# A change to a kernel

A Trainium2 kernel in raw Bass. Each change is traced through the code before it is run; then its result is given, and at the end why.

## The inputs

From the reference program:

~~~python
D_MODEL = 1024
BATCH = 1
SEQ = 256
DEPTH = 2
HG_HEADS = 4
HG_DIM = 128
HG_WIDTH = HG_HEADS * HG_DIM
HG_CHUNK = 64
AT_HEADS = 4
AT_DIM = 64
AT_WIDTH = AT_HEADS * AT_DIM
MOBA_BLOCK = 256
MOBA_TOPK = 3
MOBA_QBLOCK = 64
REL_BUCKETS = 32
REL_MAX_DIST = 1024
CV_GROUPS = 4
CV_WIDTH = CV_GROUPS * 64
CV_KERNEL = 3
D_MIX = HG_WIDTH + AT_WIDTH + CV_WIDTH
D_IN = 4 * HG_WIDTH + 3 * AT_WIDTH + 3 * CV_WIDTH
D_FF = 2816
EPS = 1e-6
kernel_name = 'hybrid_hgrn2_moba_shortconv'
_drawn_inputs = setup_inputs
def setup_inputs(seed: int = 0) -> dict:
    key = jax.random.key(seed)
    ks = jax.random.split(key, 16)
    f32 = jnp.float32
    def nrm(k, shape, fan_in):
        return jax.random.normal(k, shape, f32) * (fan_in ** -0.5)
    return {
        'x': jax.random.normal(ks[0], (BATCH, SEQ, D_MODEL), f32),
        'norm_w': 1.0 + 0.05 * jax.random.normal(ks[1], (DEPTH, 6, D_MODEL), f32),
        'ffn1_wg': nrm(ks[2], (DEPTH, D_MODEL, D_FF), D_MODEL),
        'ffn1_wu': nrm(ks[3], (DEPTH, D_MODEL, D_FF), D_MODEL),
        'ffn1_wd': nrm(ks[4], (DEPTH, D_FF, D_MODEL), D_FF),
        'mix_w_in': nrm(ks[5], (DEPTH, D_MODEL, D_IN), D_MODEL),
        'mix_w_out': nrm(ks[6], (DEPTH, D_MIX, D_MODEL), D_MIX),
        'hg_lb': jax.random.normal(ks[7], (DEPTH, HG_WIDTH), f32),
        'hg_norm_w': 1.0 + 0.05 * jax.random.normal(ks[8], (DEPTH, HG_DIM), f32),
        'conv_w': nrm(ks[9], (DEPTH, CV_KERNEL, CV_WIDTH), CV_KERNEL),
        'ffn2_wg': nrm(ks[10], (DEPTH, D_MODEL, D_FF), D_MODEL),
        'ffn2_wu': nrm(ks[11], (DEPTH, D_MODEL, D_FF), D_MODEL),
        'ffn2_wd': nrm(ks[12], (DEPTH, D_FF, D_MODEL), D_FF),
        'rel_bias': 0.5 * jax.random.normal(ks[13], (REL_BUCKETS, AT_HEADS), f32),
    }
def setup_inputs(seed=0):
    import zlib
    import numpy as np
    out = dict(_drawn_inputs(seed))
    spreads = {}
    factors = {}
    for name, (base, spread) in spreads.items():
        noise = np.random.default_rng([zlib.crc32(name.encode()), seed]).standard_normal(out[name].shape)
        drawn = base * np.exp(spread * noise) if base else spread * noise
        out[name] = __import__('jax').numpy.asarray(drawn.astype(out[name].dtype))
    for name, factor in factors.items():
        out[name] = (out[name] * factor).astype(out[name].dtype)
    return out
~~~

## The kernel

This version passes the check below. Parts that the changes do not touch are left out, as marked.

~~~python
from contextlib import ExitStack
import math
import concourse.bass as bass
from concourse import mybir
LAYERS, SEQ, DM, DFF = 2, 256, 1024, 2816
P = 128
TILES = SEQ // P
KT = DM // P
HG_HEADS, AT_HEADS, AT_DIM = 4, 4, 64
HG_WIDTH, AT_WIDTH, CV_WIDTH, TAPS = HG_HEADS * P, AT_HEADS * AT_DIM, 256, 3
BUCKETS, MAX_DIST = 32, 1024
EPS = 1e-6
NORMS = 6
SUB_FACTOR = (0.5, 1.0, 0.5)
FT = DFF // P
RING = 6
HALF = 512
FFN_UNITS = 3 * FT
W_IN_BLOCKS = {"hq": 0, "hf": 4, "hi": 8, "hg": 12, "aq": 16, "ak": 18, "av": 20, "cb": 22, "cc": 24, "ch": 26}
PAIRS = [("hi", 0), ("hi", 2), ("hf", 0), ("hf", 2), ("hq", 0), ("hq", 2), ("aq", 0), ("ak", 0), ("av", 0),
         ("cc", 0), ("ch", 0), ("cb", 0), ("hg", 0), ("hg", 2)]
OUT_ORDER = [6, 7, 4, 5, 0, 1, 2, 3]
NPAIR = len(PAIRS)
MIX_UNITS = 2 * NPAIR + KT
UNITS = 2 * FFN_UNITS + MIX_UNITS
FFN_BASE = [0, FFN_UNITS + MIX_UNITS]
MIX_BASE = FFN_UNITS
LEAD = 5
LEVELS = [64, 32, 16, 8, 4, 2, 1]
NLV = len(LEVELS)
FIRST_LEVEL_STEP = 5
FROM = 2
MASKED = -1e30
ACT_STEPS, DVE_STEPS, POOL_STEPS = 15, 117, 12
E_MAX = 2.0 ** 60
def bucket(dist):
    dist = max(dist, 0)
    exact = BUCKETS // 2
    if dist < exact:
        return dist
    return min(BUCKETS - 1, exact + int(math.log(dist / exact) / math.log(MAX_DIST / exact) * (BUCKETS - exact)))
class Count:
    def __init__(self, semaphore, *rounds):
        self.semaphore, self.rounds, self.n, self.loops = semaphore, rounds, 0, []
    def enter(self, register):
        self.loops.append((register, self.n))
    def leave(self, times):
        each = self.rounds[len(self.loops) - 1]
        _, before = self.loops.pop()
        assert self.n - before == each, (self.n - before, each)
        self.n = before + each * times
    def done(self, instruction):
        instruction.then_inc(self.semaphore, 1)
        self.n += 1
    def wait(self, engine):
        value = self.n
        for (register, _), each in zip(self.loops, self.rounds):
            value = register * each + value
        engine.wait_ge(self.semaphore, value)
def trunk(nc, x_in, norm_w, f1_wg, f1_wu, f1_wd, w_in, w_out, hg_lb, hg_nw, conv_w,
          f2_wg, f2_wu, f2_wd, rel_bias, dist_onehot, out, bias_scratch):
    f32, f32r, u32, i32 = mybir.dt.float32, mybir.dt.float32r, mybir.dt.uint32, mybir.dt.int32
    ALU, ACT, AX = mybir.AluOpType, mybir.ActivationFunctionType, mybir.AxisListType
    ffn_w = [(f1_wg, f1_wu, f1_wd), (f2_wg, f2_wu, f2_wd)]
    with ExitStack() as ctx:
        def sb(name, shape, dt=f32):
            return ctx.enter_context(nc.sbuf_tensor(name, shape, dt))
        def sem(name):
            return ctx.enter_context(nc.semaphore(name))
# ... lines 70 to 72 left out
        nw = sb("nw", [P, 3, DM])
        xT = sb("xT", [P, 2, KT, SEQ], f32r)
        hT = sb("hT", [P, 2, 2, SEQ], f32r)
        mixT = sb("mixT", [P, 2, KT, SEQ], f32r)
        ident = sb("ident", [P, P])
        ones = sb("ones", [P, P])
# ... lines 79 to 96 left out
        Q = sb("Q", [P, HG_HEADS, SEQ])
        B = sb("B", [P, HG_HEADS, SEQ])
        K = sb("K", [P, HG_HEADS, SEQ])
        D = sb("D", [P, HG_HEADS, SEQ])
        KL = sb("KL", [P, HG_HEADS, SEQ])
        QL = sb("QL", [P, HALF])
        S = sb("S", [P, HG_HEADS * TILES, P])
        S10 = sb("S10", [P, HG_HEADS, P])
        V = sb("V", [P, TILES, HG_WIDTH])
        G = sb("G", [P, HG_HEADS, SEQ])
        AQ = sb("AQ", [P, 2, SEQ])
        KZ = sb("KZ", [P, AT_HEADS, SEQ])
        AV = sb("AV", [P, TILES, AT_WIDTH])
        PA = sb("PA", [P, AT_HEADS, P])
        PB = sb("PB", [P, AT_HEADS, SEQ])
        PTA = sb("PTA", [P, AT_HEADS, P])
        PTB = sb("PTB", [P, 2, AT_HEADS, P])
        C = sb("C", [P, 2, SEQ])
        U = sb("U", [P, 2, SEQ + 2])
        Y = sb("Y", [P, 2, SEQ])
# ... lines 117 to 124 left out
        def level_exponents(engine, m, half):
            at = slice(half * HALF, (half + 1) * HALF)
            v = flat(B)[:, at].rearrange("p (g n) -> p g n", n=2 * m)
            return engine.tensor_tensor(flat(D)[:, at].rearrange("p (g n) -> p g n", n=2 * m), v,
                                        v[:, :, m - 1:m].broadcast_to([P, HALF // (2 * m), 2 * m]), ALU.subtract)
        hidden_of = lambda g: mixT[:, :, 0, :] if g == FT - 1 else hT[:, g % 2, :, :]
        ff = [flat(K)[:, 0:HALF], flat(K)[:, HALF:2 * HALF]]
        Z = ctx.enter_context(nc.psum_tensor("Z", [P, 2, HALF], f32))
        ACC = ctx.enter_context(nc.psum_tensor("ACC", [P, 4, HALF], f32))
        AUX = ctx.enter_context(nc.psum_tensor("AUX", [P, 2, HALF], f32))
# ... lines 135 to 148 left out
        exponents, decays, level_in, level_ps, level_out, k_ready, own_ps, own_out, b_ready, pool_exponents = (
            sem("exponents"), sem("decays"), sem("level_in"), sem("level_ps"), sem("level_out"), sem("k_ready"), sem("own_ps"), sem("own_out"), sem("b_ready"),
            sem("pool_exponents"))
        qk_ps, logits, probs, pnorm, pT_ps, pT, at_ps = (
            sem("qk_ps"), sem("logits"), sem("probs"), sem("pnorm"), sem("pT_ps"), sem("pT"), sem("at_ps"))
        gate_tanh, gate_done, conv_in, mix_f, mix_hi, mix_lo = (
            sem("gate_tanh"), sem("gate_done"), sem("conv_in"), sem("mix_f"), sem("mix_hi"), sem("mix_lo"))
        o_ps, o_sq, ss_ps, o_rs, out_done = sem("o_ps"), sem("o_sq"), sem("ss_ps"), sem("o_rs"), sem("out_done")
        block = ctx.enter_context(nc.Block())
        @block.sync
        def _(sp):
            def load(layer, u, src, more=0, rounds=0, slots=1):
                if u < RING and rounds == 0:
                    sp.wait_ge(split_done, layer * (UNITS + u - RING + 1) + FROM)
                else:
                    if slots:
                        sp.wait_ge(split_done, layer * UNITS + more + (u - RING + slots) + FROM)
                sp.dma_start(raw[:, u % RING, :].rearrange("p (k n) -> p k n", n=src.shape[-1]), src)\
                  .then_inc(raw_loaded[u % RING], 16)
            def cols(w, layer, c):
                n = w.shape[2]
                return bass.AP(tensor=w.tensor, offset=sp.snap(layer * (w.shape[1] * n) + c),
                               ap=[[n, P], [P * n, KT], [1, P]])
            def rows(w, layer, r):
                n = w.shape[2]
                return bass.AP(tensor=w.tensor, offset=sp.snap(layer * (w.shape[1] * n) + r * n),
                               ap=[[n, P], [P * n, 1], [1, n]])
            sp.dma_start(onehot[:, :], dist_onehot).then_inc(onehot_loaded, 16)
            sp.dma_start(relb[:, :], rel_bias).then_inc(onehot_loaded, 16)
            with sp.Fori(0, LAYERS) as layer:
# ... lines 179 to 200 left out
                for i, start in enumerate(starts[:-1]):
                    load(layer, MIX_BASE + i, cols(w_in, layer, start) if i < 2 * NPAIR else rows(w_out, layer, start),
                         slots=0 if start == 0 else 2 if starts[i + 1] == 0 else 1)
                ffn(1)
# ... lines 205 to 211 left out
            def link(ins):
                chain.done(ins)
                chain.wait(pool)
            def norm_load(i, layer):
                row = norm_w[bass.ds(layer, 1), i:i + 1, :].rearrange("a b n -> (a b) n")
                pool.dma_start(nw[:, i % 3, :], row.broadcast_to([P, DM])).then_inc(nw_loaded[i % 3], 16)
            def norm_used(i, layer):
                pool.wait_ge(x_done if i % 2 else xn_ready, layer * NORMS + 2 * (i // 2) + 2 + FROM)
            def inverse_rms(i, layer, factor):
                for t in range(TILES):
                    pool.wait_ge(sq_ready, layer * 18 + 6 * (i // 2) + (2 * t + 4 if i % 2 else t + 1))
                    v, eps = st[:, t, 2:3], EPS / factor ** 2
                    link(pool.tensor_scalar(v, st[:, t, 0:1], st[:, t, 1:2], eps, ALU.add, ALU.add) if i % 2 else
                         pool.tensor_scalar(v, st[:, t, 0:1], eps, None, ALU.add))
                    pool.tensor_tensor(st[:, t, 3:4], v, minus_half[:, :], ALU.pow).then_inc(rms_ready, 1)
# ... lines 227 to 284 left out
        def _(act):
# ... lines 286 to 296 left out
            with act.Fori(0, LAYERS) as layer:
                chain.enter(layer)
                def U_(u, more=0):
                    return layer * UNITS + more + u
                def split(u, more=0, rounds=0):
                    act.wait_ge(raw_loaded[u % RING], (layer * (UNITS // RING) + rounds + (u // RING + 1)) * 16)
                    act.wait_ge(unit_used, (layer * UNITS if u < RING else U_(u - RING + 1, more)) + FROM)
                    act.activation(wsp[:, u % RING, 0, :], raw[:, u % RING, :], ACT.Copy).then_inc(hi_done, 1)
                def squares(src, t, i=0, factor=1.0):
                    act.activation(junk[t][:, i * HALF:i * HALF + src.shape[-1]], src, ACT.Square, scale=DM ** -0.5 / factor,
                                   accum_out=st[:, t, i:i + 1])\
                       .then_inc(sq_ready, 1)
                def pre(s, fills):
# ... lines 310 to 312 left out
                    for u in fills[0]:
                        split(u)
                    for t in range(TILES):
                        for h in range(2):
                            act.wait_ge(xpose_done, layer * 12 + 4 * s + 2 * t + h + 1)
                            act.activation(xT[:, 0, 4 * h:4 * h + 4, t * P:(t + 1) * P],
                                           AUX[:, h, :].rearrange("p (k n) -> p k n", k=4), ACT.Copy)\
                               .then_inc(xhi_done, 1)
                        for u in fills[1 + t]:
                            split(u)
                def post(s):
                    for t in range(TILES):
                        if t == 0:
                            act.wait_ge(acc_ready, layer * 3 + s + 1)
                        else:
                            act.wait_ge(unit_used, U_((FFN_UNITS, FFN_BASE[1], UNITS)[s]) + FROM)
                        squares(ACC[:, 2 * t, :], t, 0, SUB_FACTOR[s])
                        act.wait_ge(scaled, layer * 12 + 4 * s + 2 * t + 1)
                        squares(ACC[:, 2 * t + 1, :], t, 1, SUB_FACTOR[s])
                def ffn(f):
                    base = FFN_BASE[f]
                    def gate(g, more=0):
                        used = 2 if g == 0 else 3 * g if g == FT - 1 else 3 * g + 1
                        act.wait_ge(unit_used, U_(base + used, more) + FROM)
                        act.activation(ff[g % 2][:, 0:SEQ], Z[:, g % 2, 0:SEQ], ACT.Tanh, scale=0.5)\
                           .then_inc(tanh_ready, 1)
                    for g in range(2):
                        gate(g)
                        for i in range(3):
                            split(base + LEAD + 3 * g + i)
                    with act.Fori(0, (FT - 4) // 2) as j:
                        for g in range(2, 4):
                            gate(g, j * RING)
                            for i in range(3):
                                split(base + LEAD + 3 * g + i, j * RING, j)
                    last = FT - 2
                    gate(last)
                    split(base + FFN_UNITS - 1)
                    if f == 0:
                        split(base + FFN_UNITS)
                    gate(last + 1)
                    if f == 0:
                        for i in range(1, LEAD - 1):
                            split(base + FFN_UNITS + i)
                def mixer():
                    base = MIX_BASE
                    def evac(p, dst, src):
                        act.activation(dst, src, ACT.Copy).then_inc(z_evac, 1)
                    for q in range(NPAIR + KT // 2):
                        split(base + LEAD + 2 * q)
                        if q < NPAIR:
                            if q == 0:
                                act.wait_ge(start_ps, layer + 1)
                            else:
                                act.wait_ge(unit_used, U_(base + 2 * q + 2) + FROM)
                            z = Z[:, q % 2, :]
                            name, first = PAIRS[q]
                            two = z.rearrange("p (h t) -> p h t", h=2)
                            if name == "hf":
                                act.activation(K[:, first:first + 2, :], two, ACT.Exp, scale=-1.0).then_inc(z_evac, 1)
                            elif name == "hq":
                                evac(q, Q[:, first:first + 2, :], two)
                            elif name == "aq":
                                evac(q, AQ[:, :, :], two)
                            elif name == "ak":
                                chain.done(act.activation(KZ[0:AT_DIM, 0:4:2, :], two[0:AT_DIM, :, :], ACT.Copy))
                                evac(q, KZ[AT_DIM:P, 1:4:2, :], two[AT_DIM:P, :, :])
                            elif name == "av":
                                evac(q, AV[:, :, :], two)
                            elif name == "hi":
                                evac(q, V[:, q, :], z)
                            elif name == "hg":
                                act.activation(G[:, first:first + 2, :], two, ACT.Tanh, scale=0.5)\
                                   .then_inc(gate_tanh, 1)
                            elif name == "cc":
                                evac(q, C[:, :, :], two)
                        if q == 3:
                            split(base + LEAD + 2 * q + 1)
                            act.wait_ge(e_clamped, layer + 1)
                            chain.done(act.activation(flat(D), flat(K), ACT.Ln, bias=1.0))
                            for h in range(HG_HEADS):
                                chain.done(act.activation(B[:, h, :], K[:, h, :], ACT.Ln, bias=1.0,
                                                          scale=lb[:, h:h + 1]))
                            chain.wait(act)
                            act.activation(flat(KL), flat(D), ACT.Exp, scale=-1.0).then_inc(logs_ready, 1)
                        n = q - FIRST_LEVEL_STEP
                        if 0 <= n <= NLV:
                            act.wait_ge(exponents, layer * (NLV + 1) + n + 1)
                            if n < NLV:
                                act.wait_ge(pool_exponents, layer * NLV + n + 1)
                            if n < NLV:
                                v = flat(D).rearrange("p (g q m) -> p g q m", q=2, m=LEVELS[n])
                                chain.done(act.activation(v[:, :, 0, :], v[:, :, 0, :], ACT.Exp, scale=-1.0))
                                act.activation(v[:, :, 1, :], v[:, :, 1, :], ACT.Exp).then_inc(decays, 1)
                            else:
                                chain.done(act.activation(D[:, :, 0:P], D[:, :, 0:P], ACT.Exp, scale=-1.0))
                                act.activation(D[:, :, P:SEQ], B[:, :, P:SEQ], ACT.Exp).then_inc(decays, 1)
                        if q == 11:
                            act.wait_ge(pT_ps, layer + 1)
                            act.activation(PTA[:, :, :], AUX[:, 0, :].rearrange("p (h t) -> p h t", h=4), ACT.Copy)\
                               .then_inc(pT, 1)
                            act.activation(PTB[:, :, :, :].rearrange("p a h t -> p a (h t)"), ACC[:, 2:4, :], ACT.Copy)\
                               .then_inc(pT, 1)
                        if q == 13:
                            act.wait_ge(at_ps, layer + 1)
                            act.activation(mixT[:, 0, 4:6, :], AUX[:, 1, :].rearrange("p (a t) -> p a t", a=2),
                                           ACT.Copy).then_inc(mix_hi, 1)
                        if q != 3 and q < NPAIR + KT // 2 - 1:
                            split(base + LEAD + 2 * q + 1)
                        if q == 8:
                            act.wait_ge(logits, layer + 1)
                            for h in range(AT_HEADS):
                                act.activation(PA[:, h, :], PA[:, h, :], ACT.Exp, bias=snmax[:, h:h + 1],
                                               accum_out=ssum[:, h:h + 1]).then_inc(probs, 1)
                                act.activation(PB[:, h, :], PB[:, h, :], ACT.Exp, bias=snmax[:, 4 + h:5 + h],
                                               accum_out=ssum[:, 4 + h:5 + h]).then_inc(probs, 1)
                        if q == 11:
                            act.wait_ge(mix_f, layer * 2 + 1)
                            act.activation(mixT[:, 0, 6:8, :], Y[:, :, :], ACT.Copy).then_inc(mix_hi, 1)
                        if q == NPAIR - 1:
                            act.wait_ge(o_ps, layer + 1)
                            act.activation(flat(D), AUX[:, :, :].rearrange("p a b -> p (a b)"), ACT.Square)\
                               .then_inc(o_sq, 1)
                        if q == NPAIR:
                            act.wait_ge(ss_ps, layer + 1)
                            chain.done(act.activation(flat(K), Z[:, :, :].rearrange("p a b -> p (a b)"), ACT.Ln,
                                                      bias=eps4[:, :], scale=4.0 / P))
                            chain.wait(act)
                            act.activation(flat(K), flat(K), ACT.Exp, scale=-0.5).then_inc(o_rs, 1)
                        if q == NPAIR + 1:
                            act.wait_ge(mix_f, layer * 2 + 2)
                            act.activation(mixT[:, 0, 0:4, :], Q[:, :, :], ACT.Copy).then_inc(mix_hi, 1)
                pre(0, ([0], [1], [2, 3, 4]))
                ffn(0)
                post(0)
                pre(1, ([], [MIX_BASE + LEAD - 1], []))
                mixer()
                post(1)
                pre(2, ([], [FFN_BASE[1] + LEAD - 1], []))
                ffn(1)
                post(2)
                chain.leave(LAYERS)
        @block.vector
        def _(dve):
            chain = Count(dve_chain, DVE_STEPS, 4)
            def link(ins):
                chain.done(ins)
                chain.wait(dve)
# ... lines 461 to 465 left out
            link(dve.tensor_tensor(mx, a[0], a[1], ALU.max))
            link(dve.tensor_tensor(e0, a[0], mx, ALU.subtract))
            dve.tensor_tensor(e1, a[1], mx, ALU.subtract).then_inc(lb_shifted, 1)
            dve.wait_ge(lb_exp, 1)
            link(dve.tensor_tensor(tot, e0, e1, ALU.add))
# ... lines 471 to 473 left out
            link(dve.tensor_tensor(cum, s0, s1, ALU.add))
            link(dve.tensor_tensor(lb_all[:, 0, 0:HG_HEADS], s0, s0, ALU.subtract))
            link(dve.tensor_tensor(lb_all[:, 1, 0:HG_HEADS], cum, s0, ALU.subtract))
            link(dve.tensor_scalar(lb_all[:, :, HG_HEADS:], lb_all[:, :, 0:HG_HEADS], -1.0, 1.0, ALU.mult, ALU.add))
            dve.wait_ge(brow_ps, 1)
            dve.tensor_copy(brow[:, :], AUX[0:AT_HEADS, 0, 0:3 * P]).then_inc(brow_sb, 1)
            with dve.Fori(0, LAYERS) as layer:
                chain.enter(layer)
                def U_(u, more=0):
                    return layer * UNITS + more + u
                def split(u, more=0):
                    dve.wait_ge(hi_done, U_(u + 1, more))
                    dve.tensor_tensor(wsp[:, u % RING, 1, :], raw[:, u % RING, :],
                                      wsp[:, u % RING, 0, :].bitcast(f32), ALU.subtract).then_inc(split_done, 1)
                def weights_of(i):
                    dve.wait_ge(nw_loaded[i % 3], (layer * 2 + (i // 3 + 1)) * 16)
                    return nw[:, i % 3, :]
                def inverse_rms(i, t):
                    dve.wait_ge(rms_ready, layer * 12 + 2 * i + t + 1)
                    return st[:, t, 3:4]
                def pre(s, fills):
                    w = weights_of(2 * s)
                    for t in range(TILES):
                        r = inverse_rms(2 * s, t)
                        dve.scalar_tensor_tensor(xn[t], x[:, t, :], r, w, ALU.mult, ALU.mult).then_inc(xn_ready, 1)
                        if t == 0:
                            for u in fills[0]:
                                split(u)
                    for t in range(TILES):
                        at = slice(t * P, (t + 1) * P)
                        for h in range(2):
                            dve.wait_ge(xhi_done, layer * 12 + 4 * s + 2 * t + h + 1)
                            dve.tensor_tensor(xT[:, 1, 4 * h:4 * h + 4, at],
                                              AUX[:, h, :].rearrange("p (k n) -> p k n", k=4),
                                              xT[:, 0, 4 * h:4 * h + 4, at].bitcast(f32), ALU.subtract)\
                               .then_inc(xlo_done, 1)
                        for u in fills[1 + t]:
                            split(u)
                def post(s):
                    w = weights_of(2 * s + 1)
# ... lines 514 to 528 left out
                def ffn(f):
                    base = FFN_BASE[f]
                    def hidden(g, more=0, rounds=0):
                        dve.wait_ge(tanh_ready, layer * (2 * FT) + rounds + (FT * f + g + 1))
                        e, h = ff[g % 2][:, 0:SEQ], ff[g % 2][:, SEQ:2 * SEQ]
                        link(dve.scalar_tensor_tensor(e, e, 1.0, Z[:, g % 2, 0:SEQ], ALU.add, ALU.mult))
                        link(dve.scalar_tensor_tensor(h, e, 0.5, Z[:, g % 2, SEQ:2 * SEQ], ALU.mult, ALU.mult))
                        to = hidden_of(g)
                        if 2 <= g < FT - 1:
                            dve.wait_ge(unit_used, U_(base + 4 + 3 * (g - 2) + 1, more) + FROM)
                        dve.tensor_copy(to[:, 0, :], h).then_inc(z_free, 1)
                        dve.wait_ge(z_free, layer * (2 * FT) + rounds + (FT * f + g + 1))
                        dve.tensor_tensor(to[:, 1, :], h, to[:, 0, :].bitcast(f32), ALU.subtract)\
                           .then_inc(h_ready, 1)
                    for g in range(2):
                        hidden(g)
                        for i in range(3):
                            split(base + LEAD + 3 * g + i)
                    with dve.Fori(0, (FT - 4) // 2) as j:
                        chain.enter(j)
                        for g in range(2, 4):
                            hidden(g, j * RING, j * 2)
                            for i in range(3):
                                split(base + LEAD + 3 * g + i, j * RING)
                        chain.leave((FT - 4) // 2)
                    last = FT - 2
                    hidden(last)
                    split(base + FFN_UNITS - 1)
                    if f == 0:
                        split(base + FFN_UNITS)
                    hidden(last + 1)
                    if f == 0:
                        for i in range(1, LEAD - 1):
                            split(base + FFN_UNITS + i)
                def mixer():
                    base = MIX_BASE
                    z_of = lambda q: Z[:, q % 2, :].rearrange("p (h t) -> p h t", h=2)
                    dve.wait_ge(consts_ready, 2)
                    dve.wait_ge(consts_loaded, 32)
                    chain.done(dve.tensor_copy(lb[:, :], lb_all[:, bass.ds(layer, 1), :].rearrange("p a n -> p (a n)")))
                    chain.done(dve.tensor_copy(cw[:, :], cw_all[:, bass.ds(layer, 1), :].rearrange("p a n -> p (a n)")))
                    link(dve.tensor_copy(hnw[:, :], nw_all[:, bass.ds(layer, 1)]))
                    dve.wait_ge(bias_ready, 1)
                    link(dve.memset(S[:, :, :], 0.0))
                    for q in range(NPAIR + KT // 2):
                        if q == 3:
                            dve.wait_ge(z_evac, layer * 10 + 4)
                            dve.tensor_scalar(flat(K), flat(K), E_MAX, None, ALU.min).then_inc(e_clamped, 1)
                        if q == 4:
                            dve.wait_ge(logs_ready, layer + 1)
                            chain.done(dve.tensor_tensor(flat(B), flat(B), flat(D), ALU.subtract))
                            for h in range(HG_HEADS):
                                ins = dve.scalar_tensor_tensor(K[:, h, :], K[:, h, :], lb[:, HG_HEADS + h:HG_HEADS + h + 1],
                                                               KL[:, h, :], ALU.mult, ALU.mult)
                                if h < HG_HEADS - 1:
                                    chain.done(ins)
                            ins.then_inc(k_ready, 1)
                            chain.wait(dve)
                            dve.tensor_tensor_scan(flat(B), keep[:, :, :].rearrange("p g t -> p (g t)"), flat(B),
                                                   0.0, ALU.mult, ALU.add).then_inc(b_ready, 1)
                            dve.wait_ge(b_ready, layer + 1)
                        n = q - FIRST_LEVEL_STEP
                        if 1 <= n <= NLV:
                            dve.wait_ge(level_in, layer * (NLV + 1) + n)
                        if 0 <= n < NLV:
                            m = LEVELS[n]
                            level_exponents(dve, m, 1).then_inc(exponents, 1)
                        if n == NLV:
                            dve.tensor_tensor(D[:, :, 0:P], B[:, :, 0:P],
                                              B[:, :, P - 1:P].broadcast_to([P, HG_HEADS, P]), ALU.subtract)\
                               .then_inc(exponents, 1)
                        split(base + LEAD + 2 * q)
                        if q < 5:
                            split(base + LEAD + 2 * q + 1)
                        if 0 <= n <= NLV:
                            dve.wait_ge(decays, layer * (NLV + 1) + n + 1)
                            dve.wait_ge(z_evac, layer * 10 + 6)
                            if n:
                                dve.wait_ge(level_ps, layer * (NLV + 1) + n)
                            if n < NLV:
                                by = lambda t: flat(t).rearrange("p (g q m) -> p g q m", q=2, m=LEVELS[n])
                                chain.done(dve.tensor_tensor(by(KL)[:, :, 0, :], by(K)[:, :, 0, :], by(D)[:, :, 0, :],
                                                             ALU.mult))
                                dve.tensor_tensor(QL[:, :].rearrange("p (g m) -> p g m", m=LEVELS[n]),
                                                  by(Q)[:, :, 1, :], by(D)[:, :, 1, :], ALU.mult).then_inc(level_in, 1)
                            else:
                                chain.done(dve.tensor_tensor(KL[:, :, 0:P], K[:, :, 0:P], D[:, :, 0:P], ALU.mult))
                                dve.tensor_tensor(QL[:, :].rearrange("p (g m) -> p g m", m=P),
                                                  Q[:, :, P:SEQ], D[:, :, P:SEQ], ALU.mult).then_inc(level_in, 1)
                        if 5 <= q < NPAIR + KT // 2 - 1:
                            split(base + LEAD + 2 * q + 1)
                        if q == FIRST_LEVEL_STEP + 1:
                            dve.wait_ge(own_ps, layer + 1)
                            mask = ident[:, :].bitcast(u32).rearrange("p (g t) -> p g t", g=1).broadcast_to([P, 8, P])
                            dve.memset(spare[:, 3:4], 0.0)
                            dve.copy_predicated(S[:, :, :], mask, ACC[:, 2:4, :].rearrange(
                                "p a (g t) -> p (a g) t", t=P)).then_inc(own_out, 1)
                            dve.wait_ge(own_out, layer + 1)
                        c = n - 1
                        if 0 <= c <= NLV:
                            dve.wait_ge(level_ps, layer * (NLV + 1) + c + 1)
                            if c:
                                dve.wait_ge(level_out, layer * (NLV + 1) + c)
                            if c < NLV:
                                m = LEVELS[c]
                                into = S[:, :, :].rearrange("p g (j q m) -> p g j q m", q=2, m=m)[:, :, :, 1, :]
                                mask = level_mask[:, c, :].bitcast(u32).rearrange("p (g j m) -> p g j m", g=1, m=m)\
                                    .broadcast_to([P, 8, P // (2 * m), m])
                                dve.memset(spare[:, 3:4], 0.0)
                                dve.copy_predicated(into, mask, ACC[:, c % 2, :].rearrange(
                                    "p (g j m) -> p g j m", g=8, m=m)).then_inc(level_out, 1)
                            else:
                                dve.tensor_copy(S10[:, :, :], ACC[:, NLV % 2, :].rearrange("p (h t) -> p h t", h=4))\
                                   .then_inc(level_out, 1)
                        if q == 8:
                            dve.wait_ge(qk_ps, layer + 1)
                            scale = float(AT_DIM) ** -0.5
                            chain.done(dve.scalar_tensor_tensor(
                                PA[:, :, :], AUX[:, 0, :].rearrange("p (h t) -> p h t", h=4), scale,
                                bias[:, :, P:2 * P], ALU.mult, ALU.add))
                            link(dve.scalar_tensor_tensor(
                                PB[:, :, :], ACC[:, 2:4, :].rearrange("p a (h t) -> p (a h) t", t=SEQ), scale,
                                bias[:, :, :], ALU.mult, ALU.add))
                            chain.done(dve.reduce_max(smax[:, 0:4], PA[:, :, :], AX.X))
                            link(dve.reduce_max(smax[:, 4:8], PB[:, :, :], AX.X))
                            dve.tensor_scalar(snmax[:, :], smax[:, :], -1.0, None, ALU.mult).then_inc(logits, 1)
                        if q == 9:
                            dve.wait_ge(probs, layer * 8 + 8)
                            link(dve.reciprocal(srec[:, :], ssum[:, :]))
                            chain.done(dve.tensor_tensor(PA[:, :, :], PA[:, :, :], srec[:, 0:4].rearrange(
                                "p (h a) -> p h a", a=1).broadcast_to([P, 4, P]), ALU.mult))
                            dve.tensor_tensor(PB[:, :, :], PB[:, :, :], srec[:, 4:8].rearrange(
                                "p (h a) -> p h a", a=1).broadcast_to([P, 4, SEQ]), ALU.mult).then_inc(pnorm, 1)
                        if q < NPAIR and PAIRS[q][0] == "hg":
                            first = PAIRS[q][1]
                            part = G[:, first:first + 2, :]
                            dve.wait_ge(gate_tanh, layer * 2 + first // 2 + 1)
                            dve.scalar_tensor_tensor(part, part, 1.0, z_of(q), ALU.add, ALU.mult).then_inc(gate_done, 1)
                        if q == 10:
                            dve.wait_ge(z_evac, layer * 10 + 10)
                            dve.wait_ge(unit_used, U_(base + 2 * q + 2) + FROM)
                            dve.tensor_tensor(U[:, :, 2:], z_of(q), C[:, :, :], ALU.mult).then_inc(conv_in, 1)
                            dve.wait_ge(conv_in, layer + 1)
                            tap = lambda i, c_: cw[:, 2 * i + c_:2 * i + c_ + 1]
                            for c_ in range(2):
                                chain.done(dve.tensor_scalar(Y[:, c_, :], U[:, c_, 2:], tap(2, c_), None, ALU.mult))
                            for i in (1, 0):
                                chain.wait(dve)
                                for c_ in range(2):
                                    chain.done(dve.scalar_tensor_tensor(Y[:, c_, :], U[:, c_, i:i + SEQ], tap(i, c_),
                                                                        Y[:, c_, :], ALU.mult, ALU.add))
                            chain.wait(dve)
                        if q == 11:
                            dve.wait_ge(unit_used, U_(base + 2 * q + 2) + FROM)
                            dve.tensor_tensor(Y[:, :, :], z_of(q), Y[:, :, :], ALU.mult).then_inc(mix_f, 1)
                        if q == 12:
                            dve.wait_ge(mix_hi, layer * 3 + 1)
                            dve.tensor_tensor(mixT[:, 1, 6:8, :], Y[:, :, :], mixT[:, 0, 6:8, :].bitcast(f32),
                                              ALU.subtract).then_inc(mix_lo, 1)
                        if q == NPAIR - 1:
                            dve.wait_ge(mix_hi, layer * 3 + 2)
                            dve.tensor_tensor(mixT[:, 1, 4:6, :], AUX[:, 1, :].rearrange("p (a t) -> p a t", a=2),
                                              mixT[:, 0, 4:6, :].bitcast(f32), ALU.subtract).then_inc(mix_lo, 1)
                            dve.wait_ge(gate_done, layer * 2 + 2)
                            dve.wait_ge(o_sq, layer + 1)
                            link(dve.scalar_tensor_tensor(flat(Q), AUX[:, :, :].rearrange("p a b -> p (a b)"),
                                                          hnw[:, :], flat(G), ALU.mult, ALU.mult))
                        if q == NPAIR + 1 - 1:
                            dve.wait_ge(o_rs, layer + 1)
                            dve.tensor_tensor(flat(Q), flat(Q), flat(K), ALU.mult).then_inc(mix_f, 1)
                        if q == NPAIR + 1:
                            dve.wait_ge(mix_hi, layer * 3 + 3)
                            dve.tensor_tensor(mixT[:, 1, 0:4, :], Q[:, :, :], mixT[:, 0, 0:4, :].bitcast(f32),
                                              ALU.subtract).then_inc(mix_lo, 1)
                pre(0, ([0], [1], [2, 3, 4]))
                ffn(0)
                post(0)
                pre(1, ([], [MIX_BASE + LEAD - 1], []))
                mixer()
                post(1)
                pre(2, ([], [FFN_BASE[1] + LEAD - 1], []))
                ffn(1)
                post(2)
                chain.leave(LAYERS)
        @block.tensor
        def _(pe):
            pe.wait_ge(onehot_loaded, 32)
            pe.matmul(AUX[0:AT_HEADS, 0, 0:P], relb[:, :], onehot[:, 0:P], start=True, stop=True)\
              .then_inc(unit_used, FROM)
            pe.matmul(AUX[0:AT_HEADS, 0, P:3 * P], relb[:, :], onehot[:, P:3 * P], start=True, stop=True)\
              .then_inc(brow_ps, 1)
            pe.wait_ge(consts_ready, 1)
            PRODUCTS = ((0, 0), (0, 1), (1, 0))
            with pe.Fori(0, LAYERS) as layer:
                def U_(u, more=0):
                    return layer * UNITS + more + u
                def feature_major(dst, u, more=0):
                    pe.wait_ge(split_done, U_(u + 1, more) + FROM)
                    for k in range(KT):
                        for a, b in PRODUCTS:
                            ins = pe.matmul(dst, wsp[:, u % RING, a, k * P:(k + 1) * P], xT[:, b, k, :],
                                            start=(k == 0 and a + b == 0), stop=(k == KT - 1 and a == 1))
                    ins.then_inc(unit_used, 1)
                def token_major(dst, t, u, units, ks=range(KT)):
                    pe.wait_ge(split_done, U_(u + units) + FROM)
                    s = u % RING
                    for k in ks:
                        for a, b in PRODUCTS:
                            ins = pe.matmul(dst.rearrange("p (c n) -> p c n", c=units),
                                            xT[:, b, k, t * P:(t + 1) * P], wsp[:, s:s + units, a, k * P:(k + 1) * P],
                                            start=(k == 0 and a + b == 0), stop=(k == KT - 1 and a == 1))
                    return ins
                def down_tile(left, u, t, first, last, more=0):
                    for a, b in PRODUCTS:
                        for h in range(2):
                            ins = pe.matmul(ACC[:, 2 * t + h, :], left[:, b, t * P:(t + 1) * P],
                                            wsp[:, u % RING, a, h * HALF:(h + 1) * HALF],
                                            start=(first and a + b == 0), stop=(last and a == 1))
                    return ins
                def down(left, u, first, more=0):
                    pe.wait_ge(split_done, U_(u + 1, more) + FROM)
                    down_tile(left, u, 0, first, False)
                    down_tile(left, u, 1, first, False).then_inc(unit_used, 1)
                def down_last(lefts, u, ready):
                    for i in range(2):
                        pe.wait_ge(split_done, U_(u + i + 1) + FROM)
                        if ready:
                            pe.wait_ge(*ready[i])
                        ins = down_tile(lefts[i], u + i, 0, False, i == 1)
                    ins.then_inc(acc_ready, 1)
                    for i in range(2):
                        down_tile(lefts[i], u + i, 1, False, i == 1).then_inc(unit_used, 1)
                def transposes(s, t):
                    pe.wait_ge(xn_ready, layer * NORMS + 2 * s + t + 1 + FROM)
                    for h in range(2):
                        if t:
                            pe.wait_ge(xlo_done, layer * 12 + 4 * s + h + 1)
                        for k in range(4):
                            ins = pe.transpose(AUX[:, h, k * P:(k + 1) * P],
                                               xn[t][:, (4 * h + k) * P:(4 * h + k + 1) * P], ident[:, :])
                        ins.then_inc(xpose_done, 1)
                def pre(s):
                    for t in range(TILES):
                        transposes(s, t)
                    pe.wait_ge(xlo_done, layer * 12 + 4 * s + 4)
                def pre_and_first_units(s, u):
                    transposes(s, 0)
                    pe.wait_ge(xlo_done, layer * 12 + 4 * s + 1)
                    token_major(Z[:, 0, :], 0, u, 4, range(KT // 2))
                    pe.wait_ge(xlo_done, layer * 12 + 4 * s + 2)
                    transposes(s, 1)
                    token_major(Z[:, 0, :], 0, u, 4, range(KT // 2, KT)).then_inc(start_ps, 1)
                    pe.wait_ge(xlo_done, layer * 12 + 4 * s + 4)
                    token_major(Z[:, 1, :], 1, u, 4).then_inc(unit_used, 4)
                def ffn(f):
                    base = FFN_BASE[f]
                    def gate_up(g, u, more=0, rounds=0):
                        if g >= 2:
                            pe.wait_ge(z_free, layer * (2 * FT) + rounds + (FT * f + g - 1))
                        feature_major(Z[:, g % 2, 0:SEQ], u, more)
                        feature_major(Z[:, g % 2, SEQ:2 * SEQ], u + 1, more)
                    def ready(g, rounds=0):
                        return h_ready, layer * (2 * FT) + rounds + (FT * f + g + 1)
                    def down_of(g, u, more=0, rounds=0, first=False):
                        pe.wait_ge(*ready(g, rounds))
                        down(hidden_of(g), u, first, more)
# ... lines 795 to 806 left out
                def mixer():
                    base = MIX_BASE
                    pe.wait_ge(consts_ready, 2)
                    pre_and_first_units(1, base)
                    for q in range(2, NPAIR):
                        if q == 12:
                            pe.wait_ge(conv_in, layer + 1)
# ... lines 814 to 844 left out
                        if q == 8:
                            pe.wait_ge(z_evac, layer * 10 + 8)
                            pe.wait_ge(own_out, layer + 1)
                            for h in range(AT_HEADS):
                                pe.matmul(AUX[:, 0, h * P:(h + 1) * P], AQ[:, h // 2, 0:P], KZ[:, h, 0:P],
                                          start=True, stop=True)
                            for h in range(AT_HEADS):
# ... lines 852 to 854 left out
                        if q == 10:
                            pe.wait_ge(pnorm, layer + 1)
                            for h in range(AT_HEADS):
                                pe.transpose(AUX[:, 0, h * P:(h + 1) * P], PA[:, h, :], ident[:, :])
                                for b in range(2):
                                    ins = pe.transpose(ACC[:, 2 + b, h * P:(h + 1) * P],
                                                       PB[:, h, b * P:(b + 1) * P], ident[:, :])
                            ins.then_inc(pT_ps, 1)
                        if q == 12:
                            pe.wait_ge(pT, layer * 2 + 2)
                            for h in range(AT_HEADS):
                                rows_ = slice(AT_DIM * (h % 2), AT_DIM * (h % 2) + AT_DIM)
                                to = AUX[rows_, 1, h // 2 * SEQ:(h // 2 + 1) * SEQ]
                                v = lambda b: AV[:, b, h * AT_DIM:(h + 1) * AT_DIM]
                                pe.matmul(to[:, 0:P], v(0), PTA[:, h, :], start=True, stop=True)
                                pe.matmul(to[:, P:SEQ], v(0), PTB[:, 0, h, :], start=True, stop=False)
                                ins = pe.matmul(to[:, P:SEQ], v(1), PTB[:, 1, h, :], start=False, stop=True)
                            ins.then_inc(at_ps, 1)
                    pe.wait_ge(level_out, layer * (NLV + 1) + NLV + 1)
                    pe.wait_ge(mix_lo, layer * 3 + 2)
                    pe.wait_ge(z_evac, layer * 10 + 9)
                    for h in range(HG_HEADS):
                        to = AUX[:, h // 2, h % 2 * SEQ:(h % 2 + 1) * SEQ]
                        v = lambda b: V[:, b, h * P:(h + 1) * P]
                        pe.matmul(to[:, 0:P], v(0), S[:, 2 * h, :], start=True, stop=True)
# ... lines 880 to 882 left out
                    for o, kt in enumerate(OUT_ORDER):
# ... lines 884 to 890 left out
                        if o % 2 == 0 and o <= 4:
                            pe.wait_ge(mix_lo, layer * 3 + o // 2 + 1)
                        if o < KT - 2:
                            down(mixT[:, :, kt, :], base + 2 * NPAIR + o, o == 0)
                    down_last([mixT[:, :, kt, :] for kt in OUT_ORDER[-2:]], base + 2 * NPAIR + KT - 2, None)
                pre(0)
                ffn(0)
# ... lines 898 to 900 left out
INPUTS = ["x", "norm_w", "ffn1_wg", "ffn1_wu", "ffn1_wd", "mix_w_in", "mix_w_out", "hg_lb", "hg_norm_w", "conv_w",
          "ffn2_wg", "ffn2_wu", "ffn2_wd", "rel_bias"]
def kernel(**inputs):
# ... lines 904 to 911 left out
    args = [nc.dram_tensor(n, a.shape, f32, kind="ExternalInput").ap() for n, a in arrays.items()]
    out = nc.dram_tensor("out_0", (1, SEQ, DM), f32, kind="ExternalOutput").ap()
    scratch = nc.dram_tensor("bias_scratch", (AT_HEADS, 3 * P), f32, kind="Internal").ap()
# ... lines 915 to 918 left out
~~~

## The check

Each version is built for the chip and then run in the instruction-level simulator with its race detector on. The run must end, and the outputs must be finite and agree with the reference within bounds. A version can fail by a data race, a semaphore race, a deadlock, NaN or inf, wrong values, a read of memory that it has not written, or a refusal by the build. The simulator fills memory that was never written with NaN and refuses most reads of bytes that still belong to an earlier tile. The race detector takes semaphore waits and drains, with what follows from them, as order. Queue order serves between TensorE's matmuls and transposes, except in the row-tile case below; on another engine it does not order a compute instruction's write after an earlier compute instruction's read, whatever the distance. It also counts as data races, when nothing orders them, two engines on one PSUM bank and 32-partition quadrant, reads included; two matmuls from different row tiles of one tiling mode into one bank and quadrant; and two Pool instructions in which different Q7 cores both read or both write the same 16 partitions, the cores being counted from each operand's start partition. A wait on an engine's compute instruction covers its earlier compute instructions. Most reads of SBUF or PSUM bytes last written under another tensor's name are refused, padding included.

## Change 1, to the kernel above

~~~diff
--- before.py
+++ after.py
@@ -360,6 +360,10 @@
                         act.activation(dst, src, ACT.Copy).then_inc(z_evac, 1)
                     for q in range(NPAIR + KT // 2):
                         split(base + LEAD + 2 * q)
+                        if q == 13:
+                            act.wait_ge(at_ps, layer + 1)
+                            act.activation(mixT[:, 0, 4:6, :], AUX[:, 1, :].rearrange("p (a t) -> p a t", a=2),
+                                           ACT.Copy).then_inc(mix_hi, 1)
                         if q < NPAIR:
                             if q == 0:
                                 act.wait_ge(start_ps, layer + 1)
@@ -413,10 +417,6 @@
                                .then_inc(pT, 1)
                             act.activation(PTB[:, :, :, :].rearrange("p a h t -> p a (h t)"), ACC[:, 2:4, :], ACT.Copy)\
                                .then_inc(pT, 1)
-                        if q == 13:
-                            act.wait_ge(at_ps, layer + 1)
-                            act.activation(mixT[:, 0, 4:6, :], AUX[:, 1, :].rearrange("p (a t) -> p a t", a=2),
-                                           ACT.Copy).then_inc(mix_hi, 1)
                         if q != 3 and q < NPAIR + KT // 2 - 1:
                             split(base + LEAD + 2 * q + 1)
                         if q == 8:
@@ -598,6 +598,10 @@
                                               B[:, :, P - 1:P].broadcast_to([P, HG_HEADS, P]), ALU.subtract)\
                                .then_inc(exponents, 1)
                         split(base + LEAD + 2 * q)
+                        if q == 13:
+                            dve.wait_ge(mix_hi, layer * 3 + 2)
+                            dve.tensor_tensor(mixT[:, 1, 4:6, :], AUX[:, 1, :].rearrange("p (a t) -> p a t", a=2),
+                                              mixT[:, 0, 4:6, :].bitcast(f32), ALU.subtract).then_inc(mix_lo, 1)
                         if q < 5:
                             split(base + LEAD + 2 * q + 1)
                         if 0 <= n <= NLV:
@@ -615,7 +619,7 @@
                                 chain.done(dve.tensor_tensor(KL[:, :, 0:P], K[:, :, 0:P], D[:, :, 0:P], ALU.mult))
                                 dve.tensor_tensor(QL[:, :].rearrange("p (g m) -> p g m", m=P),
                                                   Q[:, :, P:SEQ], D[:, :, P:SEQ], ALU.mult).then_inc(level_in, 1)
-                        if 5 <= q < NPAIR + KT // 2 - 1:
+                        if 5 <= q < NPAIR - 1:
                             split(base + LEAD + 2 * q + 1)
                         if q == FIRST_LEVEL_STEP + 1:
                             dve.wait_ge(own_ps, layer + 1)
@@ -640,6 +644,8 @@
                             else:
                                 dve.tensor_copy(S10[:, :, :], ACC[:, NLV % 2, :].rearrange("p (h t) -> p h t", h=4))\
                                    .then_inc(level_out, 1)
+                        if NPAIR - 1 <= q < NPAIR + KT // 2 - 1:
+                            split(base + LEAD + 2 * q + 1)
                         if q == 8:
                             dve.wait_ge(qk_ps, layer + 1)
                             scale = float(AT_DIM) ** -0.5
@@ -686,9 +692,6 @@
                             dve.tensor_tensor(mixT[:, 1, 6:8, :], Y[:, :, :], mixT[:, 0, 6:8, :].bitcast(f32),
                                               ALU.subtract).then_inc(mix_lo, 1)
                         if q == NPAIR - 1:
-                            dve.wait_ge(mix_hi, layer * 3 + 2)
-                            dve.tensor_tensor(mixT[:, 1, 4:6, :], AUX[:, 1, :].rearrange("p (a t) -> p a t", a=2),
-                                              mixT[:, 0, 4:6, :].bitcast(f32), ALU.subtract).then_inc(mix_lo, 1)
                             dve.wait_ge(gate_done, layer * 2 + 2)
                             dve.wait_ge(o_sq, layer + 1)
                             link(dve.scalar_tensor_tensor(flat(Q), AUX[:, :, :].rearrange("p a b -> p (a b)"),
~~~

### Trace

1. Hunks, in order.
 - ACT q=13: the `at_ps` wait and the copy of AUX bank 1 to `mixT[:, 0, 4:6, :]` (incs `mix_hi`) move ahead of the q=13 tanh.
 - The old ACT place is removed; it stood after the tanh and before `split(base+32)`.
 - DVE q=13: the `mix_hi` wait and the subtract into `mixT[:, 1, 4:6, :]` (incs `mix_lo`) move to just after `split(base+31)`.
 - DVE second split: limited to `5 <= q < NPAIR - 1`; for q=13..16 it goes after the `c` block.
 - The old DVE subtract at `q == NPAIR - 1` is removed with its wait.

2. Does the earlier ACT wait close a cycle? Entering q=13, ACT runs `split(base+31)`, which needs `unit_used` through unit base+25, so PE's q=12 units. It then needs `at_ps`, issued by PE at q=12. PE waits there for `conv_in` (DVE q=10) and `pT` count 2 (ACT q=11). Units 24 and 25 were split by DVE at q=9 and q=10. None of these needs ACT's q=13 tanh. PE's level lines are left out, but in the passing order DVE's level-7 copy already stood behind `split(base+32)`, whose `hi_done` followed the ACT copy. So PE's `at_ps` could never have needed that copy. No cycle here.

3. Does DVE stall at its new wait? `split(base+31)` needs ACT's `hi_done`, given at the start of ACT q=13; `mix_hi` 3*layer+2 comes from the next ACT instruction. Layer 0 needs 2: one from q=11 and one from here. Layer 1 needs 5, after three per layer. DVE owes ACT nothing between these points, so the wait is met.

4. Split order. q=12 does units 29, 30; q=13 does 31 and then 32 after the `c` block; q=14 does 33, 34; q=15 does 35, 36; q=16 does 37, 38; q=17 does 39 only. The sequence is unchanged, so `split_done` values keep their meaning. At q=13 n=8 and c=7: `level_ps` value 8 and `level_out` value 7 precede the S10 copy. PE's level 7 needs `level_in` 8 from DVE q=12, not unit 32. For q=14 and later c exceeds NLV, so the move has nothing to pass.

5. PSUM bank AUX 1. PE writes it under `at_ps`; ACT reads after that wait; DVE reads after `mix_hi`; PE overwrites in the `o` products only after `pe.wait_ge(mix_lo, layer * 3 + 2)`. Write, read, read, write are all chained. The printed q=10 transposes use AUX bank 0 and ACC 2 and 3, ahead of `at_ps`. A left-out PE line at q=13 touching AUX cannot be inspected.

6. Operands. `mixT` chunks 4:6 get their high half from ACT and their low half from DVE, each once per layer, in the same forms as before. DVE has one PSUM input, AUX. The `down` over chunks 4 and 5 waits for `mix_lo` 2 at o=2. Previous readers in the earlier layer finished before `acc_ready` and `unit_used` in that layer's `post`.

7. `mix_lo` 2 now comes before level_out 8 and before the second gate. What did that wait carry? S and S10: PE has its own `pe.wait_ge(level_out, layer * (NLV + 1) + NLV + 1)`. D: ACT's Square overwrites it after `o_ps`, which follows level_out 8 and hence DVE's q=12 reads. These are closed.

8. The gate reads `z_of(13)`, Z bank 1, and incs `gate_done`. Formerly it preceded `mix_lo` 2 on DVE, so that wait also covered this read. The sum-of-squares product later writes both Z banks (ACT reads them under `ss_ps`). Does anything still order the gate before that write? `o_sq` covers ACT's tanh but not DVE's gate. The unit-32 split now and before precedes the gate, so `split_done` up to 33 does not cover it. The product's waits lie in the left-out lines 884 to 890; a `gate_done` wait there would close this, and the printed lines do not show one. This remains the open point, not a proven fault.

9. The rest of DVE q=13: `gate_tanh` 2 is given by ACT after the moved copy, which needs PE units 26 and 27, both split at q=10 and q=11. Then `gate_done` 2 and `o_sq` precede the write of Q. ACT's `o_ps` needs `mix_lo` 2 and level_out 8, both earlier on DVE now. No new loop appears.

10. Weighing: semaphore totals, split order and AUX hand-offs hold, and no deadlock is found. The riskiest access is the Z bank 1 write by the sum-of-squares product against the gate's read; if it had relied on `mix_lo` 2, a data race would come first. The new AUX read itself is closed by PE's `mix_lo` wait. With no fault shown in the printed lines, the forecast is that it should pass, with that reservation.

Verdict before the run: it passes the check (chance of passing: 66 in 100).

### Result

The version passed the check.

## Why change 1 passed

A near version deadlocked:

~~~text
DeadlockException: Deadlock detected!
simulate(): machine quiescent with 14 timeline(s) still parked — deadlock:
  Core 0: DVE waits for an instruction of its own.
  The program has branches, so an instruction said to be still to come may never run.
  Core 0: DVE is stuck at I-2195 (EventSemaphore, just before kernel.py:696): gate_done (Sem161) is 1 and must be >= 2. DVE I-2189 (TensorScalarPtr, kernel.py:672) adds 1 on each pass of its loop, and DVE is stuck in that loop at I-2195; 1 more instruction would add to it
~~~

From that version to this one:

~~~diff
--- before.py
+++ after.py
@@ -692,4 +692,5 @@
                             dve.tensor_tensor(mixT[:, 1, 6:8, :], Y[:, :, :], mixT[:, 0, 6:8, :].bitcast(f32),
                                               ALU.subtract).then_inc(mix_lo, 1)
+                        if q == NPAIR - 1:
                             dve.wait_ge(gate_done, layer * 2 + 2)
                             dve.wait_ge(o_sq, layer + 1)
~~~

The change removes the lines that opened the body of `if q == NPAIR - 1:` on DVE and leaves `dve.wait_ge(gate_done, layer * 2 + 2)` and `dve.wait_ge(o_sq, layer + 1)` there. The guard keeps them right. `PAIRS` has `("hg", 0)` at q=12 and `("hg", 2)` at q=13, and each gate adds 1 to `gate_done`. NPAIR is 14, so at q=13 DVE issues the second gate first and then waits for 2, which it can reach.

In the near version the guard is absent, so the waits fall under `if q == 12:`. Only the first gate has been issued then. The message fits: `gate_done` is 1 and must be >= 2, and DVE waits for an instruction of its own, its q=13 gate, which sits behind that wait in its queue. The code and the message decide it: an engine cannot wait on an increment it issues later itself.

Of the other orders, the hand-offs of AUX bank 1 hold on the printed lines. The moved subtract waits for `mix_hi` 3*layer+2, which ACT gives at q=13 after `at_ps`. The printed PE products overwrite AUX bank 1 only after `pe.wait_ge(mix_lo, layer * 3 + 2)`, and their read of S follows PE's own `level_out` wait; the lines that read S10 are left out.

On a chip. No chip run of this version is shown, and a pass in the simulator leaves that open.

The trace in hindsight. The forecast was right. Steps 3, 5 and 7 decided it: the earlier `mix_hi` wait is met, the AUX bank 1 hand-offs are chained, and `level_out` stands apart from `mix_lo`. Step 9 puts `gate_done` 2 before the write of Q, but does not test that the guard still places the wait at q=13, which is what the near version got wrong. Step 8 rested on left-out lines, for the order of the gate's Z read before the later Z write. The pass shows the detector reported no race there, though not which line orders it.

To carry over. When a block is moved out of an `if q == ...` body that also holds waits, check that the waits left behind stay under the same step. Each wait must come after the same engine's increments that it counts.
